# A change to a kernel

A Trainium2 kernel in raw Bass. Each change is traced through the code before it is run; then its result is given, and at the end why.

## The inputs

From the reference program:

~~~python
D_MODEL = 2048
BATCH = 1
SEQ = 256
DEPTH = 2
DEC_BATCH = 8
DEC_SEQ = 4
PAST_LEN = 2048
PAGE_SIZE = 128
N_META = 16
POOL_WINDOWS = (2, 4, 8, 16)
N_POOL_GROUPS = len(POOL_WINDOWS)
POOL_GROUP = D_MODEL // N_POOL_GROUPS
POOL_STATE = max(POOL_WINDOWS) - 1
HEAD_SIZE = 64
N_HEADS = D_MODEL // HEAD_SIZE
DECAY_LORA = max(32, int(round(1.8 * D_MODEL ** 0.5 / 32)) * 32)
AAA_LORA = max(32, int(round(1.8 * D_MODEL ** 0.5 / 32)) * 32)
MV_LORA = max(32, int(round(1.3 * D_MODEL ** 0.5 / 32)) * 32)
GATE_LORA = max(32, int(round(0.6 * D_MODEL ** 0.8 / 32)) * 32)
D_FF = ((8 * D_MODEL // 3 + 127) // 128) * 128
CONV_WIDTH = 3
N_POOL_LAYERS = (DEPTH + 1) // 2
N_RWKV_LAYERS = DEPTH // 2
NORM_EPS = 1e-6
GN_EPS = 64e-5
kernel_name = "poolformer_rwkv7_convffn_hybrid_step"
~~~

The reference program's inputs, by name, type and shape:

~~~text
x_prompt: float32 [1, 256, 2048]
x_sample: float32 [8, 4, 2048]
state_pool: float32 [1, 8, 15, 2048]
state_rwkv_shift: float32 [1, 8, 2048]
state_rwkv_wkv: float32 [1, 8, 32, 64, 64]
state_ffn_conv: float32 [2, 8, 2, 11008]
meta_tokens: float32 [16, 2048]
norm_mix: float32 [2, 2048]
norm_ffn: float32 [2, 2048]
norm_out: float32 [2048]
pool_w: float32 [1, 4, 512, 512]
pool_scale: float32 [1, 2048]
rwkv_mu: float32 [1, 6, 2048]
rwkv_wr: float32 [1, 2048, 2048]
rwkv_wk: float32 [1, 2048, 2048]
rwkv_wv: float32 [1, 2048, 2048]
rwkv_wo: float32 [1, 2048, 2048]
rwkv_w0: float32 [1, 2048]
rwkv_w1: float32 [1, 2048, 96]
rwkv_w2: float32 [1, 96, 2048]
rwkv_a0: float32 [1, 2048]
rwkv_a1: float32 [1, 2048, 96]
rwkv_a2: float32 [1, 96, 2048]
rwkv_v0: float32 [0, 2048]
rwkv_v1: float32 [0, 2048, 64]
rwkv_v2: float32 [0, 64, 2048]
rwkv_g1: float32 [1, 2048, 256]
rwkv_g2: float32 [1, 256, 2048]
rwkv_kk: float32 [1, 2048]
rwkv_ka: float32 [1, 2048]
rwkv_rk: float32 [1, 32, 64]
rwkv_lnw: float32 [1, 2048]
rwkv_lnb: float32 [1, 2048]
ffn_w_in: float32 [2, 2048, 11008]
ffn_conv_w: float32 [2, 3, 11008]
ffn_conv_b: float32 [2, 11008]
ffn_w_out: float32 [2, 5504, 2048]
~~~

## The kernel

This version passes the check below. Parts that the changes do not touch are left out, as marked.

~~~python
import math
import numpy as np
import concourse.bass as bass
from concourse import mybir
D = 2048
N_META, SEQ = 16, 256
PROMPT = N_META + SEQ
NSEQ, TSAMPLE = 8, 4
TOK = PROMPT + NSEQ * TSAMPLE
KT = D // 128
D_FF = 5504
FT = D_FF // 128
LAYERS = 2
POOL_STATE = 15
WINDOWS = (2, 4, 8, 16)
HEADS, HS = 32, 64
PAIRS = HEADS // 2
C = 64
CHUNKS = 5
PADTOK = C * CHUNKS
TAIL = 4 * C
TAILP = PROMPT - TAIL
EXT = 2 + PROMPT + NSEQ * (2 + TSAMPLE)
CONVW = EXT - 2
ROW0 = N_META - 2
ROWS1 = TOK - ROW0
KEPT = TOK - N_META
NORM0 = (0, 0, 0, ROW0, N_META)
PEXT = POOL_STATE + PROMPT + NSEQ * (POOL_STATE + TSAMPLE)
PS0 = POOL_STATE + PROMPT
NORM_EPS = 1e-6
GN_EPS = 64e-5
LORA = 96
NORM_FLOOR = 1e-24
LN_SCALE = 65536.0
RSTEPS = 5
DECAY_SCALE = -float(np.exp(-0.5))
SEGS = (16, 16, 11)
SEG0 = (0, 16, 32)
PHASES = [("pool", 2, (8, 8, 8, 8))]
def _ffn_phases(layer):
    for s, n in enumerate(SEGS):
        PHASES.append((f"in{layer}{s}", n, (8, 8, 8, 8)))
        PHASES.append((f"out{layer}{s}", 8, (8, n - 8, 8, n - 8)))
_ffn_phases(0)
KL = [("k", 0), ("k", 1), ("k", 2), ("k", 3), ("k", 4), ("w", 0), ("k", 5), ("k", 6), ("k", 7), ("a", 0),
      ("k", 8), ("k", 9), ("g", 0), ("g", 1)] + [("k", i) for i in range(10, 16)]
W_GROUP, A_GROUP, G_GROUP = 2, 4, 6
PHASES += [("kl", 10, (8, 8, 8, 8)), ("v", 8, (8, 8, 8, 8)), ("r", 8, (8, 8, 8, 8)), ("o", 8, (8, 8, 8, 8))]
_ffn_phases(1)
FIRST, COUNT = {}, {}
_g = 0
for _n, _c, _s in PHASES:
    FIRST[_n], COUNT[_n] = _g, _c
    _g += _c
GROUPS = _g
PCOL = {n: 16 * i for i, n in enumerate(
    ["mix0", "ffn0", "mix1", "ffn1", "out", "scale", "mu0", "mu1", "mu2", "mu3", "mu4", "mu5",
     "w0", "a0", "kk", "ka", "lnw", "lnb", "rk"])}
NPAR = 16 * len(PCOL)
CCOL, _at = {}, 0
for _n, _w in [("eye", C), ("gram", 2 * C), ("gram_tail", 2 * C), ("lev", 6 * C), ("seq", 9), ("rcnt", 4 * TOK)]:
    CCOL[_n] = (_at, _w)
    _at += _w
NCON = _at
NRES = CCOL["rcnt"][0]
def constants():
    out = np.zeros((128, NCON), np.float32)
    def put(name, a):
        at, w = CCOL[name]
        out[:, at:at + w] = np.asarray(a, np.float32).reshape(128, w)
    row = np.arange(128) % 64
    t = np.arange(64)
    put("eye", row[:, None] == t[None, :])
    seq = np.where(t < TAILP, 0, 1 + np.minimum((t - TAILP) // TSAMPLE, NSEQ - 1))
    dead = t >= TAILP + NSEQ * TSAMPLE
    for tail in (False, True):
        same = (seq[row][:, None] == seq[None, :]) & ~dead[row][:, None] & ~dead[None, :] if tail else np.ones((128, 64), bool)
        strict = same & (row[:, None] < t[None, :])
        upto = same & (row[:, None] <= t[None, :])
        put("gram_tail" if tail else "gram", np.concatenate([upto, strict], 1))
    lev = []
    for l in range(6):
        m = 1 << l
        r, c = (t[None, :], row[:, None]) if l == 0 else (row[:, None], t[None, :])
        low = (r // (2 * m) == c // (2 * m)) & (r % (2 * m) >= m) & (c % (2 * m) < m)
        lev.append(low + (row[:, None] == t[None, :]))
    put("lev", np.concatenate(lev, 1))
    put("seq", (seq[row][:, None] == np.arange(9)[None, :]) & ~dead[row][:, None])
    tok = np.arange(TOK)
    cnt = np.stack([np.where(tok < PROMPT, np.minimum(w, tok + 1), w) for w in WINDOWS])
    put("rcnt", np.tile((np.float32(1) / cnt.astype(np.float32)).reshape(1, -1), (128, 1)))
    return out
def ds(i, n=1):
    return slice(i, i + n) if isinstance(i, int) else bass.ds(i, n)
class Steps:
    def __init__(self, eng, sem):
        self.eng, self.sem, self.base, self.off = eng, sem, 0, 0
    def done(self, ins):
        ins.then_inc(self.sem, 1)
        self.off += 1
        return ins
    def wait(self):
        self.eng.wait_ge(self.sem, self.base + self.off)
    def enter(self, i, per):
        self.start, self.per = self.base + self.off, per
        self.base, self.off = self.start + per * i, 0
    def leave(self, count):
        assert self.off == self.per, (self.off, self.per)
        self.base, self.off = self.start + self.per * count, 0
def build(nc, W_all, L2_all, xT, params, ffnpar, consts, pool_st, shift_st, wkv_st, conv_st,
          yT, pool_out, shift_out, wkv_out, conv_out, x_spill):
    f32, f32r = mybir.dt.float32, mybir.dt.float32r
    ALU, ACT = mybir.AluOpType, mybir.ActivationFunctionType
    top = [(nc.sbuf_base + 63) // 64 * 64]
    def sb(name, shape, dt=f32, at=None):
        ptr = top if at is None else at
        t = nc.alloc_sbuf_tensor_at(name, shape, dt, offset=ptr[0]).ap()
        ptr[0] += (4 * int(np.prod(shape[1:])) + 31) // 32 * 32
        assert ptr[0] <= nc.sbuf_usable_end, (name, ptr[0])
        return t
    RAW = [sb(f"raw{q}", [128, 8 * 128]) for q in range(4)]
    WHI = [sb(f"whi{q}", [128, 8 * 128], f32r) for q in range(4)]
    WLO = [sb(f"wlo{q}", [128, 8 * 128], f32r) for q in range(4)]
    at_hh = list(top)
    pdiff_all = sb("pdiff", [128, KT, TOK], at=list(top))
    HHI = sb("h_hi", [128, KT, TOK], f32r)
    at_hl = list(top)
    HLO = sb("h_lo", [128, KT, TOK], f32r)
    HHI1 = sb("h_hi1", [128, KT, ROWS1 + 2], f32r, at=list(at_hh))[:, :, 0:ROWS1]
    HLO1 = sb("h_lo1", [128, KT, ROWS1 + 2], f32r, at=at_hl)[:, :, 0:ROWS1]
    PAR = sb("par", [128, NPAR])
    CON = sb("con", [128, NRES])
    w0_half, a0_half, ka_half, ka_rest, kk_neg = [
        sb(n, [128, KT]) for n in ("w0_half", "a0_half", "ka_half", "ka_rest", "kk_neg")]
    at_sq = list(top)
    squares, sumsq, meansq, rnorm = [sb(n, [128, TOK]) for n in ("squares", "sumsq", "meansq", "rnorm")]
    ones = sb("ones", [128, 128])
    at_mix = list(top)
    mix = [sb(f"mix{i}", [128, TOK]) for i in range(4)]
    at_x = list(top)
    at_x0 = at_x[0]
    x = sb("x", [128, KT, TOK])
    at = list(top)
    pext = sb("pext", [128, KT, PEXT], at=at)
    win = [sb(f"win{i}", [128, 4, PEXT], at=at) for i in range(5)]
    rcnt = sb("rcnt", [128, 4, TOK], at=at)
    at = list(top)
    AHI1 = sb("act_hi1", [128, 16, KEPT], f32r, at=list(at))
    ALO1 = sb("act_lo1", [128, 16, KEPT], f32r, at=[at[0] + 4 * 16 * TOK])
    AHI = sb("act_hi", [128, 16, TOK], f32r, at=at)
    ALO = sb("act_lo", [128, 16, TOK], f32r, at=at)
    uext = [sb(f"uext{i}", [128, EXT], at=at) for i in range(2)]
    conv = [sb(f"conv{i}", [128, CONVW], at=at) for i in range(2)]
    sgate = sb("sgate", [128, CONVW], at=at)
    act_f = sb("act_f", [128, TOK], at=at)
    prefix = sb("prefix", [128, 2 * FT, 16], at=at)
    ulast = sb("ulast", [128, 2 * FT, 18], at=at)
    fpar = sb("fpar", [128, 2 * FT, 4], at=at)
    at = list(top)
    k_all = sb("k_all", [128, KT, TOK], at=at)
    BHI, BLO = sb("b_hi", [128, KT, TOK], f32r, at=[at_x0]), sb("b_lo", [128, KT, TOK], f32r, at=list(at))
    r_all = sb("r_all", [128, KT, TOK], at=at)
    hidden = sb("hidden", [128, 4, TOK], at=at)
    at_h = list(at)
    h = sb("h", [128, KT, TOK], at=at)
    xx = sb("xx", [128, KT, TOK], at=at)
    shprev = sb("shift_prev", [128, KT, NSEQ], at=at)
    shlast = sb("shift_last", [128, KT, 9], at=at)
    v_all = sb("v_all", [128, KT, TOK], at=at_h)
    AR = [sb(f"ar{i}", [128, 2, PADTOK], at=at_hh) for i in range(2)]
    TK = [[sb(f"tok_{n}{i}", [128, CHUNKS, C], at=at_hh) for n in "bkv"] for i in range(2)]
    GR = [sb(f"gram{i}", [128, CHUNKS, 2, 2, C], at=at_hh) for i in range(2)]
    X = [sb(f"inv{i}", [128, 2, CHUNKS, C], at=at_hh) for i in range(2)]
    T1 = sb("t1", [128, CHUNKS, C], at=at_hh)
    PEND = [sb(f"pend{i}", [128, 13], at=at_hh) for i in range(2)]
    RHS, SS, SP, SA, S0A = [sb(n, [128, C], at=at_hh) for n in ("rhs", "ss", "sp", "sa", "s0a")]
    AT = [sb(f"a_tail{i}", [128, C], at=at_hh) for i in range(2)]
    assert at_hh[0] <= at_sq[0]
    DEC, NKK, PIN, TA, TB, TC, KP, PPT = [
        sb(n, [128, PADTOK], at=at_x) for n in ("decay", "nkk", "pinv", "ta", "tb", "tc", "kp", "ppt")]
    SOUT = sb("sout", [128, 9, C], at=at_x)
    BR, KR, VR = [sb(n, [128, PADTOK], at=at_x) for n in ("b_rows", "k_rows", "v_rows")]
    assert at_x[0] <= top[0]
    S0 = [sb(f"s0_{i}", [128, NSEQ, C], at=at_h) for i in range(2)]
    L2 = [sb(f"l2_{i}", [128, 4 * 128], at=at_h) for i in range(2)]
    SAX, VX = sb("sax", [128, 9, C], at=at_mix), sb("vx", [128, 9, C], at=at_mix)
    assert at_mix[0] <= at_x0
    YY0, SQ, SD, ZD = [sb(n, [128, TOK], at=at_sq) for n in ("yy0", "ysq", "ysd", "restart")]
    YY = [YY0, sb("yy1", [128, TOK], at=at_x)]
    assert at_x[0] <= top[0]
    bank = [nc.alloc_psum_tensor(f"bank{i}", [128, 512], f32).ap() for i in range(8)]
    def con(name):
        at_, w = CCOL[name]
        return CON[:, at_:at_ + w]
    def par(name, m):
        return PAR[:, ds(PCOL[name] + m)]
    eye = con("eye")
    mm_ = nc.tensor.matmul
    def sem(name):
        return nc.alloc_semaphore(name)
    raw_loaded = [sem(f"raw_loaded{q}") for q in range(4)]
    (whi_ready, wlo_ready, unit_used, a_free, b_free, in_loaded, pst_loaded, ffn_loaded, shift_loaded,
     pool_stored, conv0_stored, shift_stored, stored, x_done, sq_done, sums_done, ms_done, root_done,
     mix_ready, hhi_ready, h_ready, h0_ready, pdiff_ready, pool_evac,
     pool_clear, u_ready, c0_ready, silu_ready, gated, acthi_ready, act_ready, ulast_saved,
     hid_ready, spilled, refilled, chunk_clear, out_tile, shlast_ready) = [
        sem(n) for n in """whi_ready wlo_ready unit_used a_free b_free in_loaded pst_loaded ffn_loaded
        shift_loaded pool_stored conv0_stored shift_stored stored x_done sq_done sums_done ms_done root_done
        mix_ready hhi_ready h_ready h0_ready pdiff_ready pool_evac
        pool_clear u_ready c0_ready silu_ready gated acthi_ready act_ready ulast_saved
        hid_ready spilled refilled chunk_clear out_tile shlast_ready""".split()]
    ones_set, xx_ready = sem("ones_set"), sem("xx_ready")
    x_loaded = [sem(f"x_loaded{i}") for i in range(4)]
    squared, sq_used, pooled_norm, win_ready = [sem(n) for n in ("squared", "sq_used", "pooled_norm", "win_ready")]
    prefix_set = [sem(f"prefix_set{i}") for i in range(2)]
    conv_ready = [sem(f"conv_ready{i}") for i in range(2)]
    l2_loaded = [sem(f"l2_loaded{i}") for i in range(2)]
    vec_step, act_step, pool_step = sem("vec_step"), sem("act_step"), sem("pool_step")
    RSEMS = """lora_mm gate_mm kksum_mm bonus_mm trans_mm gram_mm gates_ready kp_ready kksq_ready kkroot
        bd_ready ar_ready ar_used at_ready rkk_ready vr_ready bonus_ready gg_ready tok_act tok_vec pend_ready xt2_ready x2_mm
        x2_ready t1_mm t1_ready xup_mm z_mm s0_mm s0a_ready rhs_mm rhs_ready sa_mm sa_ready
        y_mm s_mm sp_ready s_ready y_ready sax_ready vx_ready fin_mm fin_ready mean_mm centered ycsq_ready gram_b_mm
        sout_ready stk_ready trans_bk_mm var_mm var_ready gnroot scaled affine out_ready wkv_stored kkmax_ready z_left ta_ready kr_ready pool_gate act_gate""".split()
    (lora_mm, gate_mm, kksum_mm, bonus_mm, trans_mm, gram_mm, gates_ready, kp_ready, kksq_ready, kkroot,
     bd_ready, ar_ready, ar_used, at_ready, rkk_ready, vr_ready, bonus_ready, gg_ready, tok_act, tok_vec, pend_ready, xt2_ready, x2_mm,
     x2_ready, t1_mm, t1_ready, xup_mm, z_mm, s0_mm, s0a_ready, rhs_mm, rhs_ready, sa_mm, sa_ready,
     y_mm, s_mm, sp_ready, s_ready, y_ready, sax_ready, vx_ready, fin_mm, fin_ready, mean_mm, centered, ycsq_ready, gram_b_mm,
     sout_ready, stk_ready, trans_bk_mm, var_mm, var_ready, gnroot, scaled, affine, out_ready, wkv_stored,
     kkmax_ready, z_left, ta_ready, kr_ready, pool_gate, act_gate) = [sem(n) for n in RSEMS]
    xset_ready = [sem(f"xset_ready{z}") for z in range(2)]
    s0_loaded = [sem(f"s0_loaded{i}") for i in range(2)]
    FIRST_STAGE = -2
    LV = 5
    TAIL_LV = 3
    X_BEFORE = [0, 16, 64, 80, 128]
    OUT_X = {"out00": 16, "out01": 32, "out02": 48, "o": 64, "out10": 80, "out11": 96, "out12": 112}
    H_BEFORE = {"ffn0": 0, "mu2": 16, "mu1": 32, "mu4": 48, "mu5": 64, "mu3": 80, "mu0": 96, "o": 112, "ffn1": 128}
    MADE_BEFORE = {n: min(c, 112) for n, c in H_BEFORE.items() if n != "o"}
    MIXES = {"w": "mu1", "a": "mu4", "g": "mu5", "k": "mu2", "r": "mu0", "v": "mu3"}
    XX_SPLIT = 10
    def pairs_at(phase, g, q):
        n = 4 * g + q
        if phase == "v":
            return [("r", n)] if n < 8 else []
        if n < 8:
            return [("w", n)]
        if 10 <= n < 18:
            return [("a", n - 10)]
        if 18 <= n < 24:
            return [("g", p) for p in ((0, 1), (2,), (3,), (4, 5), (6,), (7,))[n - 18]]
        return [("v", n - 28)] if 28 <= n < 36 else []
    def b_read(m, tile):
        half = 3 + tile // 8
        return {"a": 4 * (G["kl"] + W_GROUP) + half, "g": 4 * (G["kl"] + A_GROUP) + half,
                "v": 4 * (G["kl"] + G_GROUP) + 4, "r": end("kl")}.get(m)
    def operand(m):
        return {"k": (HHI, HLO), "r": (HHI1, HLO1)}.get(m, (BHI, BLO))
    def shifted(tt, ts, link, k0, k1):
        k = slice(k0, k1)
        tt(xx[:, k, 1:TOK], h[:, k, 0:TOK - 1], h[:, k, 1:TOK], ALU.subtract)
        link(ts(xx[:, k, 0], h[:, k, 0], -1.0, None, ALU.mult))
        link(tt(xx[:, k, PROMPT:TOK:TSAMPLE], shprev[:, k, :], h[:, k, PROMPT:TOK:TSAMPLE], ALU.subtract))
    def windows(tt, grp, bufs, link):
        src, n = pext[:, 4 * grp:4 * grp + 4, :], 0
        for s in range(grp + 1):
            d = 1 << s
            dst = bufs[s % 2]
            n += d
            link(tt(dst[:, :, n:PEXT], src[:, :, n:PEXT], src[:, :, n - d:PEXT - d], ALU.add))
            src = dst
        return src
    def later(n):
        return not isinstance(n, int) or n > 0
    def ahead(t):
        return not isinstance(t, int) or t + 2 < PAIRS
    def made(n):
        return min(n, PAIRS) if isinstance(n, int) else n
    def by_parity(p, i):
        return 8 * p + (8 if i else 16)
    def level_chunks(l, z):
        return [0, 1] if z == 0 else [2, 3, 4] if l < TAIL_LV else [2, 3]
    def pipeline(iteration, loop, steps=None, per=0):
        iteration(FIRST_STAGE, 0, operands=False, inverse=False, chain=False, finish=False)
        iteration(-1, 1, inverse=False, chain=False, finish=False)
        iteration(0, 0, chain=False, finish=False)
        iteration(1, 1, finish=False)
        with loop(0, PAIRS // 2 - 2) as g:
            if steps:
                steps.enter(g, 2 * per)
            iteration(2 * g + 2, 0)
            iteration(2 * g + 3, 1)
        if steps:
            steps.leave(PAIRS // 2 - 2)
        iteration(PAIRS - 2, 0)
        iteration(PAIRS - 1, 1, operands=False)
        iteration(PAIRS, 0, operands=False, inverse=False)
        iteration(PAIRS + 1, 1, operands=False, inverse=False, chain=False)
    SIZES = {n: s for n, _, s in PHASES}
    NAMES = [n for n, _, _ in PHASES]
    G = FIRST
    def end(name):
        return 4 * (FIRST[name] + COUNT[name])
    def prompt(t):
        return t[..., 0:PROMPT]
    def samples(t):
        return t[:, PROMPT:TOK].rearrange("p (b e) -> p b e", b=NSEQ)
    def ext_samples(t, n):
        return t[:, n + PROMPT:].rearrange("p (b e) -> p b e", b=NSEQ)
    NPOS = (PROMPT, SEQ)
    CONVL = (CONVW, CONVW - N_META)
    def u_samples(t, layer):
        a = 2 + NPOS[layer]
        return t[:, a:a + NSEQ * (2 + TSAMPLE)].rearrange("p (b e) -> p b e", b=NSEQ)
    def conv_samples(t, layer):
        a = NPOS[layer]
        return t[:, a:a + NSEQ * (2 + TSAMPLE)].rearrange("p (b e) -> p b e", b=NSEQ)[:, :, 2:]
    def first_row(name):
        return N_META if name.startswith("out1") else ROW0 if name in ("r", "o") or name.startswith("in1") else 0
    with nc.Block() as block:
        @block.sync
        def _(sp):
            def load_group(G_, name, behind=wlo_ready):
                sizes = SIZES[name]
                for q in range(4):
                    if behind is not None:
                        sp.wait_ge(behind, 4 * G_ + (q - 3))
                    sp.dma_start(RAW[q][:, 0:sizes[q] * 128], W_all[4 * G_ + q, :, 0:sizes[q] * 128])\
                        .then_inc(raw_loaded[q], 16)
            def load_rest(name, first=1):
                with sp.Fori(0, COUNT[name] - first) as g:
                    load_group(G[name] + first + g, name)
            def load_mlp(layer):
                sp.dma_start(prefix, conv_st[layer]).then_inc(ffn_loaded, 16)
                sp.dma_start(fpar, ffnpar[layer]).then_inc(ffn_loaded, 16)
            for i in range(4):
                sp.dma_start(x[:, 4 * i:4 * i + 4, :], xT[:, 4 * i:4 * i + 4, :]).then_inc(x_loaded[i], 16)
            sp.dma_start(PAR, params).then_inc(in_loaded, 16)
            sp.dma_start(CON, consts[:, 0:NRES]).then_inc(in_loaded, 16)
            sp.dma_start(rcnt, consts[:, NRES:].rearrange("p (g t) -> p g t", g=4)).then_inc(pst_loaded, 16)
            sp.dma_start(pext[:, :, POOL_STATE + PROMPT:], pool_st).then_inc(pst_loaded, 16)
            load_group(0, "pool", None)
            load_group(1, "pool", unit_used)
            def mlp_loads(layer):
                first = f"in{layer}0"
                load_group(G[first], first, wlo_ready if layer else unit_used)
                if layer == 0:
                    sp.wait_ge(pdiff_ready, 4)
                    sp.dma_start(pool_out, pext[:, :, PROMPT:]).then_inc(pool_stored, 16)
                    sp.wait_ge(pool_stored, 16)
                    sp.wait_ge(unit_used, end("pool"))
                else:
# ... lines 353 to 381 left out
            def pair_io(p, i, weights=True, states=True):
                if weights:
                    sp.wait_ge(gg_ready, p + 1)
                    sp.dma_start(L2[i], L2_all[p + 2]).then_inc(l2_loaded[i], 16)
                sp.wait_ge(fin_ready, p)
                sp.dma_start(wkv_out[p - 1].rearrange("p (b n) -> p b n", b=9), SOUT).then_inc(wkv_stored, 16)
                if states:
                    sp.dma_start(S0[1 - i], wkv_st[p + 1].rearrange("p (b n) -> p b n", b=NSEQ)).then_inc(s0_loaded[1 - i], 16)
# ... lines 390 to 408 left out
        def _(pe):
            def three(acc, wh, wl, xh, xl, first, last):
                mm_(acc, wh, xh, start=first, stop=False)
                mm_(acc, wh, xl, start=False, stop=False)
                return mm_(acc, wl, xh, start=False, stop=last)
# ... lines 414 to 458 left out
            def norm_sum(i):
                pe.wait_ge(sq_done, KT * i)
                live = slice(NORM0[i], TOK)
                mm_(bank[7][:, live], ones, sumsq[:, live], start=True, stop=True).then_inc(sums_done, 1)
# ... lines 463 to 467 left out
            for g in range(2):
                for q in range(4):
# ... lines 470 to 474 left out
                    for i in range(2):
                        for c in range(4):
                            w = slice(128 * (4 * i + c), 128 * (4 * i + c) + 128)
                            k = 4 * grp + c
                            if g == 0 and q == 3 and i == 1 and c == 0:
                                pe.wait_ge(ms_done, 1)
                            mm = mm_(bank[2 * q + i][:, 0:TOK], RAW[q][:, w], pdiff_all[:, k, :], start=c == 0, stop=c == 3)
                    mm.then_inc(unit_used, 1)
            pe.wait_ge(pool_evac, 16)
            def mlp(layer):
                for s in range(3):
                    run(f"in{layer}{s}", *((HHI1, HLO1) if layer else (HHI, HLO)),
                        (h_ready, H_BEFORE[f"ffn{layer}"]) if s == 0 else None)
                    run(f"out{layer}{s}", *((AHI1, ALO1) if layer else (AHI, ALO)), (act_ready, FT * layer + SEG0[s]))
            mlp(0)
            norm_sum(2)
# ... lines 491 to 500 left out
            pe.wait_ge(h_ready, H_BEFORE["mu0"] + KT)
            run("r", HHI1, HLO1)
            def heads(out, weights, moving, start=True, stop=True):
                for a in range(2):
                    r = slice(HS * a, HS * a + HS)
                    mm = mm_(out(r), weights(r), moving(r), start=start, stop=stop, skip_group_check=True)
                return mm
            def head_sums(dst, src):
                return heads(lambda r: dst[r, 0:TOK], lambda r: ones[r, 0:HS], lambda r: src[r, 0:TOK])
            def turned(dst, src):
                for c in range(CHUNKS):
                    mm = heads(lambda r: dst[r, C * c:C * c + C], lambda r: src[r, C * c:C * c + C], lambda r: eye[r, :])
                return mm
# ... lines 514 to 541 left out
                def stored_states():
                    pe.wait_ge(s0_loaded[m], by_parity(j, m))
                    pe.wait_ge(tok_vec, made(t + 1))
                    for b in range(NSEQ):
                        a, z = TAILP + TSAMPLE * b, TAILP + TSAMPLE * (b + 1)
                        mm = heads(lambda r: bank[0][r, TAIL:TAIL + 2 * C].rearrange("p (w t) -> p w t", w=2)[:, :, a:z],
                                   lambda r: S0[m][r, b, :], lambda r: AR[m][r, :, TAIL + a:TAIL + z], start=b == 0)
                    mm.then_inc(s0_mm, 1)
                def rows_of_values(c):
                    return heads(lambda r: bank[1][r, 0:C], lambda r: GR[m][r, c, 1, 1, :], lambda r: TK[m][2][r, c, :], stop=c == 0)
# ... lines 552 to 581 left out
                def sa_product(c):
                    pe.wait_ge(rhs_ready, CHUNKS * j + c + 1)
                    heads(lambda r: bank[1][r, C:2 * C], lambda r: X[m][r, 1, c, :], lambda r: RHS[r, :]).then_inc(sa_mm, 1)
                def late_products(c):
                    pe.wait_ge(sa_ready, CHUNKS * j + c + 1)
                    if c < CHUNKS - 1:
                        heads(lambda r: bank[6][r, 0:C], lambda r: TK[m][0][r, c, :], lambda r: SA[r, :], start=False).then_inc(s_mm, 1)
                    mm = heads(lambda r: bank[0][r, C * c:C * c + C], lambda r: SA[r, :], lambda r: GR[m][r, c, 0, 0, :], start=False)
                    if c < CHUNKS - 1:
                        rows_of_values(c + 1)
                    else:
                        mm.then_inc(y_mm, 1)
# ... lines 594 to 675 left out
            for t in range(FIRST_STAGE, PAIRS + 2):
                iteration(t, t % 2, operands=-1 <= t < PAIRS - 1, inverse=0 <= t < PAIRS, chain=1 <= t <= PAIRS, finish=t >= 2)
            run("o", HHI1, HLO1, (h_ready, H_BEFORE["o"]))
            mlp(1)
            norm_sum(4)
        @block.scalar
        def _(act):
            steps = Steps(act, act_step)
            activation = nc.scalar.activation
            def split(G_, name, q):
                n = SIZES[name][q] * 128
                act.wait_ge(raw_loaded[q], 16 * G_ + 16)
                act.wait_ge(unit_used, 4 * G_ + (q - 3))
                activation(WHI[q][:, 0:n], RAW[q][:, 0:n], ACT.Copy).then_inc(whi_ready, 1)
            def norm_root(i):
                live = slice(NORM0[i], TOK)
                act.wait_ge(ms_done, i + 1)
                activation(rnorm[:, live], meansq[:, live], ACT.Sqrt).then_inc(root_done, 1)
            def split_rows(key, src, free, between=None):
                hi, row = (HHI1, ROW0) if key in ("mu0", "o") else (HHI, 0)
                n0 = MADE_BEFORE.get(key)
                if n0 is None:
                    act.wait_ge(out_ready, PAIRS)
                act.wait_ge(unit_used, free)
                def four_tiles(k):
                    for i in range(4):
                        if n0 is not None:
                            act.wait_ge(mix_ready, n0 + 4 * k + (i + 1))
                        activation(hi[:, 4 * k + i, :], src(4 * k + i, i)[:, row:], ACT.Copy).then_inc(hhi_ready, 1)
# ... lines 705 to 710 left out
            def residual_rows(layer, lo, hi):
                for k in range(lo, hi):
                    act.wait_ge(x_done, X_BEFORE[1 + 2 * layer] - KT + k + 1)
                    act.wait_ge(unit_used, end("o") - (1 if k < 8 else 0) if layer else 2 * (k // 4) + 2)
                    activation((HHI, HHI1)[layer][:, k, :], x[:, k, ROW0 if layer else 0:], ACT.Copy,
                               scale=par(f"ffn{layer}", k)).then_inc(hhi_ready, 1)
            def two_rows(m, p):
                hi, n0, row = operand(m)[0], H_BEFORE[MIXES[m]], first_row(m)
                if p == 0 and m == "w":
                    act.wait_ge(spilled, 16)
                if p % 4 == 0 and m != "w":
                    act.wait_ge(unit_used, b_read(m, 2 * p))
                for k in (2 * p, 2 * p + 1):
                    act.wait_ge(mix_ready, n0 + k + 1)
                    activation(hi[:, k, :], mix[k % 4][:, row:], ACT.Copy).then_inc(hhi_ready, 1)
            def up(G_, i, n, j, layer):
                col = FT * i + j
                w, kept = CONVL[layer], KEPT if layer else TOK
                act.wait_ge(u_ready, 2 * n + i + 1)
                act.wait_ge(gated, n + 1)
# ... lines 731 to 733 left out
                if i == 1:
                    act.wait_ge(conv_ready[1], n + 2)
                    activation(sgate[:, 0:w], conv[1][:, 0:w], ACT.Silu).then_inc(silu_ready, 1)
                    act.wait_ge(gated, n + 2)
                    activation((AHI, AHI1)[layer][:, j_local[0], :], act_f[:, 0:kept], ACT.Copy).then_inc(acthi_ready, 1)
            j_local = [0]
            def evac(name, G_, i, g):
# ... lines 741 to 765 left out
                def x_evac(l, z):
                    cs = level_chunks(l, z)
                    k, w = len(cs), 0 if l < LV - 1 else 1
                    act.wait_ge(xup_mm, 2 * LV * t + 2 * l + z + 1)
                    activation(X[par_][:, w:2, cs[0]:cs[0] + k, :],
                               bank[4 + z][:, C * k * w:2 * C * k].rearrange("p (w c t) -> p w c t", w=2 - w, c=k), ACT.Copy)\
                        .then_inc(xset_ready[z], 1)
# ... lines 773 to 845 left out
            def square(k):
                activation(mix[k % 4], x[:, k, :], ACT.Square).then_inc(squared, 1)
            def square_pooled(k):
                act.wait_ge(x_done, k + 1)
                if k >= 4:
                    act.wait_ge(sq_done, k - 3)
                square(k)
# ... lines 853 to 869 left out
            def transition(name):
                if name == "in00":
                    norm_root(1)
                elif name == "in10":
                    residual_rows(1, 8, KT)
                    norm_root(3)
                elif name == "o":
                    act.wait_ge(chunk_clear, 1)
                    pipeline(iteration, act.Fori, steps, 1)
                    split_rows("o", lambda k, i: r_all[:, k, :], end("v"))
# ... lines 880 to 915 left out
        def _(vec):
            steps = Steps(vec, vec_step)
            tt, ts, stt = nc.vector.tensor_tensor, nc.vector.tensor_scalar, nc.vector.scalar_tensor_tensor
            def link(ins):
                steps.done(ins)
                steps.wait()
            def split(G_, name, q):
                n = SIZES[name][q] * 128
                vec.wait_ge(whi_ready, 4 * G_ + q + 1)
                tt(WLO[q][:, 0:n], RAW[q][:, 0:n], WHI[q][:, 0:n].bitcast(f32), ALU.subtract).then_inc(wlo_ready, 1)
            def norm_scale(i):
                vec.wait_ge(*((sq_used, KT) if i == 0 else (sums_done, i)))
                live = slice(NORM0[i], TOK)
                ts(meansq[:, live], bank[7][:, live], 1.0 / D, NORM_EPS, ALU.mult, ALU.add).then_inc(ms_done, 1)
                vec.wait_ge(root_done, i + 1)
                link(nc.vector.reciprocal(rnorm[:, live], rnorm[:, live]))
            def rest_rows(key, make, src, between=None):
                n0 = H_BEFORE[key]
                hi, lo, row = (HHI1, HLO1, ROW0) if key in ("mu0", "o") else (HHI, HLO, 0)
                def two_tiles(k, i):
                    if make is not None:
                        for d in (2, 3):
                            if later(k) or i:
                                vec.wait_ge(h_ready, n0 + 4 * k + (i + d - 3))
                            make(4 * k + i + d, (i + d) % 4).then_inc(mix_ready, 1)
                    rests(k, i)
                def rests(k, i):
                    for d in (0, 1):
                        vec.wait_ge(hhi_ready, n0 + 4 * k + (i + d + 1))
                        tt(lo[:, 4 * k + i + d, :], src(4 * k + i + d, i + d)[:, row:], hi[:, 4 * k + i + d, :].bitcast(f32), ALU.subtract)\
                            .then_inc(h_ready, 1)
# ... lines 947 to 960 left out
            def residual_rests(layer, lo, hi):
                n0 = H_BEFORE[f"ffn{layer}"]
                for k in range(lo, hi):
                    vec.wait_ge(hhi_ready, n0 + k + 1)
                    stt((HLO, HLO1)[layer][:, k, :], x[:, k, ROW0 if layer else 0:], par(f"ffn{layer}", k),
                        (HHI, HHI1)[layer][:, k, :].bitcast(f32), ALU.mult, ALU.subtract).then_inc(h_ready, 1)
            def up_rows(name, G_, i, g):
                if not name.startswith("in"):
# ... lines 969 to 980 left out
            def mix_row(m, k, i):
                row = first_row(m)
                return stt(mix[i][:, row:], xx[:, k, row:], par(MIXES[m], k), h[:, k, row:], ALU.mult, ALU.add)
            def two_rows(m, p):
                hi, lo = operand(m)
                n0, row = H_BEFORE[MIXES[m]], first_row(m)
                for k in (*((0, 1) if p == 0 else ()), *((2 * p + 2, 2 * p + 3) if p < 7 else ())):
                    if k >= 4:
                        vec.wait_ge(h_ready, n0 + k - 3)
                    mix_row(m, k, k % 4).then_inc(mix_ready, 1)
                for k in (2 * p, 2 * p + 1):
                    vec.wait_ge(hhi_ready, n0 + k + 1)
                    tt(lo[:, k, :], mix[k % 4][:, row:], hi[:, k, :].bitcast(f32), ALU.subtract).then_inc(h_ready, 1)
                if p == 7:
                    vec.wait_ge(h_ready, n0 + KT)
            def evac(name, G_, i, g):
                if name.startswith("in"):
# ... lines 998 to 1007 left out
                    if i == 1:
                        vec.wait_ge(silu_ready, n + 1)
                        vec.wait_ge(conv_ready[0], n + 2)
                        p, kept, hi, lo = (SEQ, KEPT, AHI1, ALO1) if layer else (PROMPT, TOK, AHI, ALO)
                        tt(act_f[:, 0:p], conv[0][:, 0:p], sgate[:, 0:p], ALU.mult)
                        tt(act_f[:, p:kept].rearrange("p (b e) -> p b e", b=NSEQ), conv_samples(conv[0], layer),
# ... lines 1014 to 1023 left out
            def iteration(t, par_, operands=True, inverse=True, chain=True, finish=True):
                n, m, j = t + 1, 1 - par_, t - 1
                T = slice(0, TOK)
# ... lines 1027 to 1030 left out
                def norms():
                    vec.wait_ge(kkroot, n + 1)
                    stt(NKK[:, T], k_all[:, n, :], kk_neg[:, ds(n)], TC[:, T], ALU.mult, ALU.mult)
                def decays():
                    vec.wait_ge(gates_ready, n + 1)
                    if later(n):
                        vec.wait_ge(pend_ready, n)
                    link(nc.vector.tensor_tensor_scan(PPT[:, T], ZD, DEC[:, T], 0.0, ALU.max, ALU.mult))
                def inverses(lo, hi):
                    return nc.vector.reciprocal(PIN[:, lo:hi], PPT[:, lo:hi])
                def rows():
                    vec.wait_ge(ta_ready, n + 1)
                    link(stt(DEC[:, T], TA[:, T], 1.0, NKK[:, T], ALU.add, ALU.mult))
                    stt(BR, DEC, -0.5, PIN, ALU.mult, ALU.mult)
                for s_ in range(LV):
                    def t1(z):
                        cs = level_chunks(s_, z)
                        vec.wait_ge(t1_mm, 2 * LV * t + 2 * s_ + z + 1)
                        tt(T1[:, cs[0]:cs[0] + len(cs), :], bank[2 + z][:, 0:C * len(cs)].rearrange("p (c n) -> p c n", c=len(cs)),
                           lev(s_ + 1, len(cs)), ALU.mult).then_inc(t1_ready, 1)
# ... lines 1051 to 1128 left out
            def pooled_x(g, q):
                vec.wait_ge(unit_used, 4 * g + q + 1)
                for i in range(2):
                    m = 8 * g + 2 * q + i
                    stt(x[:, m, :], bank[2 * q + i][:, 0:TOK], par("scale", m), x[:, m, :], ALU.mult, ALU.add)\
                        .then_inc(pool_evac, 1)
                    vec.wait_ge(pool_evac, m + 1)
                    vec.sem_inc(x_done, 1)
# ... lines 1137 to 1143 left out
            for grp in range(4):
# ... lines 1145 to 1150 left out
                rc = rcnt[:, grp:grp + 1, :].broadcast_to([128, 4, TOK])
                pdiff = pdiff_all[:, 4 * grp:4 * grp + 4, :]
                tt(pdiff[:, :, 0:PROMPT], src[:, :, POOL_STATE:POOL_STATE + PROMPT], rc[:, :, 0:PROMPT], ALU.mult)
                for k in range(4):
                    ins = ts(samples(pdiff[:, k, :]), ext_samples(src[:, k, :], POOL_STATE)[:, :, POOL_STATE:],
                             1.0 / WINDOWS[grp], None, ALU.mult)
                link(ins)
                tt(pdiff[:, :, 0:PROMPT], pdiff[:, :, 0:PROMPT], hh[:, :, POOL_STATE:POOL_STATE + PROMPT], ALU.subtract)
                for k in range(4):
                    ins = tt(samples(pdiff[:, k, :]), samples(pdiff[:, k, :]),
                             ext_samples(hh[:, k, :], POOL_STATE)[:, :, POOL_STATE:], ALU.subtract)
                ins.then_inc(pdiff_ready, 1)
# ... lines 1163 to 1276 left out
            def pool_link(ins):
                steps.done(ins)
                steps.wait()
# ... lines 1280 to 1311 left out
            def copies(dst, src):
                return nc.gpsimd.tensor_tensor(
                    dst, src.rearrange("p (o v) -> p o v", o=1).broadcast_to([128, 9, C]),
                    con("seq").rearrange("p (s o) -> p s o", o=1).broadcast_to([128, 9, C]), ALU.mult)
# ... lines 1316 to 1352 left out
    def feat(a):
        a = np.moveaxis(a, -1, 0)
        return np.ascontiguousarray(np.moveaxis(a.reshape(KT, 128, *a.shape[1:]), 0, 1))
    def columns(w):
        k, m = w.shape
        return w.reshape(k // 128, 128, m // 128, 128).transpose(2, 1, 0, 3)
    def widened(w):
        return np.concatenate([w, np.zeros((w.shape[0], 128 - w.shape[1]), w.dtype)], 1)
    units = np.zeros((4 * GROUPS, 128, 8, 128), np.float32)
    def place(name, cols):
        u = 4 * FIRST[name]
        k = cols.shape[2]
        n = cols.shape[0]
        units[u:u + 2 * n:2] = cols[:, :, 0:8]
        units[u + 1:u + 2 * n:2, :, 0:k - 8] = cols[:, :, 8:]
# ... lines 1368 to 1404 left out
OUTPUTS = {"yT": (128, KT, KEPT), "pool_out": (128, KT, PEXT - PROMPT), "shift_out": (128, KT, 9),
           "wkv_out": (PAIRS, 128, 9 * C), "conv_out": (LAYERS, 128, 2 * FT, 18)}
INPUTS = ["W_all", "L2_all", "xT", "params", "ffnpar", "consts", "pool_st", "shift_st", "wkv_st", "conv_st"]
def kernel(**inputs):
# ... lines 1409 to 1414 left out
    ins = [nc.dram_tensor(n, arrays[n].shape, f32, kind="ExternalInput").ap() for n in INPUTS]
    outs = [nc.dram_tensor(n, s, f32, kind="ExternalOutput").ap() for n, s in OUTPUTS.items()]
    spill = nc.dram_tensor("x_spill", (128, KT, TOK), f32, kind="Internal").ap()
    build(nc, *ins, *outs, spill)
    r = _run(nc, [arrays], core_ids=[0]).results[0]
    def rows(a):
        return np.ascontiguousarray(a.transpose(2, 1, 0).reshape(a.shape[2], D))
# ... lines 1422 to 1432 left out
~~~

## The check

Each version is built for the chip and then run in the instruction-level simulator with its race detector on. The run must end, and the outputs must be finite and agree with the reference within bounds. A version can fail by a data race, a semaphore race, a deadlock, NaN or inf, wrong values, a read of memory that it has not written, or a refusal by the build. The simulator fills memory that was never written with NaN and refuses most reads of bytes that still belong to an earlier tile. The race detector takes semaphore waits and drains, with what follows from them, as order. Queue order serves between TensorE's matmuls and transposes, except in the row-tile case below; on another engine it does not order a compute instruction's write after an earlier compute instruction's read, whatever the distance. It also counts as data races, when nothing orders them, two engines on one PSUM bank and 32-partition quadrant, reads included; two matmuls from different row tiles of one tiling mode into one bank and quadrant; and two Pool instructions in which different Q7 cores both read or both write the same 16 partitions, the cores being counted from each operand's start partition. A wait on an engine's compute instruction covers its earlier compute instructions. Most reads of SBUF or PSUM bytes last written under another tensor's name are refused, padding included.

## Change 1, to the kernel above

~~~diff
--- before.py
+++ after.py
@@ -18,6 +18,7 @@
 C = 64
 CHUNKS = 5
 PADTOK = C * CHUNKS
+PITCH = 320
 TAIL = 4 * C
 TAILP = PROMPT - TAIL
 EXT = 2 + PROMPT + NSEQ * (2 + TSAMPLE)
@@ -123,12 +124,12 @@
     WHI = [sb(f"whi{q}", [128, 8 * 128], f32r) for q in range(4)]
     WLO = [sb(f"wlo{q}", [128, 8 * 128], f32r) for q in range(4)]
     at_hh = list(top)
-    pdiff_all = sb("pdiff", [128, KT, TOK], at=list(top))
-    HHI = sb("h_hi", [128, KT, TOK], f32r)
+    pdiff_all = sb("pdiff", [128, KT, PITCH], at=list(top))[:, :, 0:TOK]
+    HHI = sb("h_hi", [128, KT, PITCH], f32r)[:, :, 0:TOK]
     at_hl = list(top)
-    HLO = sb("h_lo", [128, KT, TOK], f32r)
-    HHI1 = sb("h_hi1", [128, KT, ROWS1 + 2], f32r, at=list(at_hh))[:, :, 0:ROWS1]
-    HLO1 = sb("h_lo1", [128, KT, ROWS1 + 2], f32r, at=at_hl)[:, :, 0:ROWS1]
+    HLO = sb("h_lo", [128, KT, PITCH], f32r)[:, :, 0:TOK]
+    HHI1 = sb("h_hi1", [128, KT, PITCH], f32r, at=list(at_hh))[:, :, 0:ROWS1]
+    HLO1 = sb("h_lo1", [128, KT, PITCH], f32r, at=at_hl)[:, :, 0:ROWS1]
     PAR = sb("par", [128, NPAR])
     CON = sb("con", [128, NRES])
     w0_half, a0_half, ka_half, ka_rest, kk_neg = [
@@ -147,9 +148,9 @@
     rcnt = sb("rcnt", [128, 4, TOK], at=at)
     at = list(top)
     AHI1 = sb("act_hi1", [128, 16, KEPT], f32r, at=list(at))
-    ALO1 = sb("act_lo1", [128, 16, KEPT], f32r, at=[at[0] + 4 * 16 * TOK])
-    AHI = sb("act_hi", [128, 16, TOK], f32r, at=at)
-    ALO = sb("act_lo", [128, 16, TOK], f32r, at=at)
+    ALO1 = sb("act_lo1", [128, 16, KEPT], f32r, at=[at[0] + 4 * 16 * PITCH])
+    AHI = sb("act_hi", [128, 16, PITCH], f32r, at=at)[:, :, 0:TOK]
+    ALO = sb("act_lo", [128, 16, PITCH], f32r, at=at)[:, :, 0:TOK]
     uext = [sb(f"uext{i}", [128, EXT], at=at) for i in range(2)]
     conv = [sb(f"conv{i}", [128, CONVW], at=at) for i in range(2)]
     sgate = sb("sgate", [128, CONVW], at=at)
~~~

### Trace

1. Diff in order.
   - New constant `PITCH = 320`.
   - `pdiff`, `h_hi`, `h_lo` get a tile pitch of 320 floats, sliced to `0:TOK`.
   - `h_hi1`, `h_lo1` go from pitch `ROWS1 + 2` to 320, sliced to `0:ROWS1`.
   - `ALO1` is placed at `at[0] + 4 * 16 * PITCH`; `AHI`, `ALO` get pitch 320, sliced to `0:TOK`.
   - Indirectly, everything from `PAR` on moves up, and `uext` to `fpar` move within their overlay. No semaphore, bank or instruction changes.

2. Constants. PROMPT = 272, TOK = 304, ROWS1 = 290, KEPT = 288, EXT = 322, CONVW = 320, PEXT = 15 + 272 + 152 = 439, NPAR = 304, NRES = 64 + 128 + 128 + 384 + 9 = 713. One 16-tile buffer grows from 19456 to 20480 bytes.

3. Does it still fit? In bytes from `top`:
   - RAW, WHI, WLO: 49152. HHI and HLO: 40960, giving 90112.
   - PAR 1216, giving 91328; CON 2852 rounded to 2880, giving 94208; five halves 320, giving 94528.
   - The four norm buffers 4864, giving 99392; ones 512, giving 99904; mix 4864, giving 104768; x 19456, giving 124224.
   - Pool overlay: pext 28096 + win 5 × 7040 + rcnt 4864 = 68160, ending at 192384.
   - MLP overlay: 40960 + 2624 + 2560 + 1280 + 1216 + 5504 + 6208 + 1376 = 61728, ending at 185952.
   - RWKV overlay: k_all 19456 + r_all 19456 + hidden 4864 + h 19456 + xx 19456 + 512 + 576 = 83776, ending at 208000.

   The Trainium skill gives about 208 KiB usable, 212992 bytes, which leaves 4992 for the rounded base. The old peak was 205952. The exact `sbuf_usable_end` and base are not printed, but the sum fits the stated size. A 16 KiB base with an end of 224 KiB leaves the same margin.

4. Overlay over HHI and HLO. AR 5120, TK 7680, GR 10240, X 5120, T1 1280, PEND 128, five small ones 1280, AT 512: 31360 from `at_hh`, inside 40960. `assert at_hh[0] <= at_sq[0]` holds. The other asserts compare regions that moved as a block and did not change size.

5. Do aliases of one region still line up by tile? `pdiff` and `HHI` both start at `at_hh` with pitch 320, so tile k covers bytes 1280k to 1280k + 1216 in both. `residual_rows(0, ...)` waits `unit_used` at `2 * (k // 4) + 2`. For k = 0 that is 2, for k = 5 it is 4, for k = 15 it is 8. The pool matmuls read `pdiff_all[:, k, :]` with `k = 4 * grp + c`, two units per four tiles if the eight units take the groups in order; the line defining `grp` is omitted. With equal pitch the tile released is the tile written, as under the common pitch of 304. HLO starts past the whole of pdiff.

6. HHI1 against HHI formerly had pitch 292 against 304. Now tile k of HHI1 lies within tile k of HHI, so an HHI1 write reaches no neighbour. `b_read("r")` still returns `end("kl")`, so the r operands wait for all k reads. The `o` to `ffn1` hand-over waits `end("o") - (1 if k < 8 else 0)` between two uses of HHI1 under one name and pitch. It is unaffected.

7. HHI1 and HLO1 against the pair buffers: the boundary between h_hi and h_lo moved from 19456 to 20480, so chunk buffers alias other tiles. `split_rows("o", ...)` has no `MADE_BEFORE` entry and waits `out_ready` at PAIRS before its first copy; the rests wait on `hhi_ready`. This is a wait for the whole pipeline, not for one buffer, so the new boundary exposes no early tile by the printed lines. Parts of iteration are left out and are not guessed at.

8. Are gap columns read? The matmul feed `pdiff_all[:, k, :]` and the splits `hi[:, k, :]`, `lo[:, k, :]` inherit the slice of 304 or 290 columns. The multi-tile access `pdiff[:, :, 0:PROMPT]` steps 320 and reads 272 columns that were just written. `samples(pdiff[:, k, :])` slices 272:304 and splits one contiguous run as 8 × 4, still legal. No printed rearrange merges the tile and column dims. The 16 spare floats are neither written nor read under these names. A step of 320 elements is an ordinary free-dimension step and stays inside the tensor's row; starts are multiples of 4 bytes.

9. AHI and ALO. AHI covers 0 to 20480 from overlay start, ALO 20480 to 40960. `ALO1` uses 4 * 16 * 320 = 20480, the same start as ALO; AHI1 ends at 18432, so the two do not overlap. ALO1 ends at 38912, below `uext` at 40960. A stale `TOK` there would have put it inside AHI; the hunk updates it.

10. Shifted neighbours in the pool overlay: ALO now runs into win1, `uext` lies in win1 and win2, prefix at 48640 to 54144 in win2 and win3, ulast to 60352, fpar to 61728 in win4. rcnt starts at 63296 and stays untouched. `sp.wait_ge(pdiff_ready, 4)` followed by `pool_stored` at 16 stands in `mlp_loads(0)` before the omitted remainder; after four pdiff groups all windows are consumed. The exact place of `load_mlp` is partly left out.

11. Shifted neighbours in the RWKV overlay: hidden is 38912 to 43776, h and v_all 43776 to 63232.
    - New pair: ALO's last 2048 bytes (tiles 14 and 15) under hidden. `out01` reads those tiles and `out02` needs only 11; the w hidden results come after layer 0 has finished through `norm_sum(2)`.
    - New pair: conv[0], 43584 to 44864, under the end of hidden and h tile 0. Its product reaches `act_f` and then `act_ready`, which `run("out02", ...)` waits for, before the norm that makes h.
    - prefix, ulast and fpar stay inside h and v_all, and fpar ends at 61728, below S0 and L2 at 63232. For layer 1, fpar moves from v_all tiles 11 to 13 to tiles 13 and 14. The wait before that load is omitted, so no fault can be derived from it.

12. Weighing. No printed wait depends on an old pitch, every alias pair keeps a common start, and the peak is 208000 bytes. The riskiest new access is ALO1 beside the widened AHI, closed by `at=[at[0] + 4 * 16 * PITCH]`. After it come the space margin, closed by the sum in step 3, and the omitted layer-1 load wait. The forecast is a pass.

Verdict before the run: it passes the check (chance of passing: 86 in 100).

### Result

The version passed the check. It also gave the right result on a Trainium2 chip.

## Why change 1 passed

A near version failed with a data race:

~~~text
RaceCondition: Single-core race (core 0)
WRITE(h_hi_62) without proper synchronization with prior op READ(pdiff_61) which is PE instruction #77, but this WRITE is only synchronized with PE instructions through #72.
Prior Instruction I-1197 :  PE Matmult out=[dt.float32@bank7_set:[[512, 128], [1, 304]]] in=[dt.float32@pdiff_61_set+3648:[[4864, 128], [1, 304]], dt.float32@raw3_52_set+512:[[1024, 128], [1, 128]]] start_tensor_calc=True stop_tensor_calc=False tile_size=(128, 128) tile_position=(0, 0) 
[cut]
~~~

From that version to this one:

~~~diff
--- before.py
+++ after.py
@@ -125,5 +125,5 @@
     WLO = [sb(f"wlo{q}", [128, 8 * 128], f32r) for q in range(4)]
     at_hh = list(top)
-    pdiff_all = sb("pdiff", [128, KT, TOK], at=list(top))
+    pdiff_all = sb("pdiff", [128, KT, PITCH], at=list(top))[:, :, 0:TOK]
     HHI = sb("h_hi", [128, KT, PITCH], f32r)[:, :, 0:TOK]
     at_hl = list(top)
~~~

The easiest place to break is the memory that `pdiff` and `h_hi` share. `residual_rows` writes h_hi tile k after waiting for `unit_used` at `2 * (k // 4) + 2`. That frees memory in blocks of four pdiff tiles, so by itself that wait is enough only if no h_hi tile k reaches into a later block of pdiff; it holds when tile k of both names covers the same bytes. Here both have pitch `PITCH`, so tile k starts at 1280k bytes; in the original both started at 1216k.

The near version left pdiff at `TOK`. Its message names the read at `pdiff_61_set+3648` with row step 4864. Since 4864 = 16 × 304 elements, 3648 is tile 12, bytes 14592 to 15808. `bank7` and `raw3_52_set+512` give q = 3, i = 1, c = 0; tile 12 makes `grp` 3, so this is the last unit if the units take the groups in order.

The h_hi tile is not named. It is likely tile 11: at pitch 1280 it covers 14080 to 15296, so it runs into pdiff tile 12, yet its printed wait is 6 and the last unit is the 8th. Tile 12 waits for 8. The only line that differs is the pdiff pitch.

The rule comes from the code's wait and the message; the run on the chip also gave the right result.

The trace in hindsight. The decisive step is 5, which compares the tiles of pdiff and HHI under the wait. The sums in 3 and 4 recount correctly.

False:
- Step 8, "The 16 spare floats": h_hi1 and h_lo1 use 290 of 320, leaving 30.
- Step 10, "ALO now runs into win1": it already did, since it ended at 38912 and win1 starts at 35136.
- Step 11, "New pair" for conv[0] with hidden: it was at 41536 to 42816, inside hidden; only h is new.
- Step 12, "every alias pair keeps a common start": conv[0] starts at 43584, h at 43776. Its "riskiest" ALO1 is not where the near version failed.

Steps 5, 7, 10 and 11 leaned on left-out lines; the pass settles their doubts and the space margin in 3.

To carry over. When the tile pitch of one of two names over the same memory changes and a wait frees that memory by tile number, compute each tile's byte range under both pitches, above all at the edges of the blocks that the wait releases.
